# A change to a kernel

A Trainium2 kernel in raw Bass. Each change is traced through the code before it is run; then its result is given, and at the end why.

## The inputs

From the reference program:

~~~python
D_MODEL = 1024
BATCH = 1
SEQ = 512
DEPTH = 1
MEM_LEN = 256
HG_HEADS = 4
HG_KEY_DIM = 128
HG_VAL_DIM = 128
HG_KW = HG_HEADS * HG_KEY_DIM
HG_VW = HG_HEADS * HG_VAL_DIM
HG_CHUNK = 64
ATT_Q_HEADS = 8
ATT_KV_HEADS = 2
ATT_GROUP = ATT_Q_HEADS // ATT_KV_HEADS
ATT_HEAD_DIM = 64
ATT_QW = ATT_Q_HEADS * ATT_HEAD_DIM
ATT_KVW = ATT_KV_HEADS * ATT_HEAD_DIM
WINDOW = 128
ATT_BLOCK = 128
ROPE_THETA = 500000.0
ROT_DIM = ATT_HEAD_DIM // 4
MEM_HEADS = 4
MEM_HEAD_DIM = D_MODEL // MEM_HEADS
D_FF = 2816
CONV_WIDTH = 3
NORM_EPS = 1e-6
IN_SPLITS = (HG_KW, HG_KW, HG_KW, HG_VW, HG_VW, ATT_QW, ATT_KVW, ATT_KVW, D_MODEL, D_MODEL)
IN_COLS = sum(IN_SPLITS)
SPLIT_IDX = [int(c) for c in np.cumsum(IN_SPLITS)[:-1]]
CHUNK = 64
Q_BLOCK = 128
EPS = 1e-6
MLA_HEADS = 8
MLA_NOPE = 64
MLA_ROPE = 32
MLA_V = 64
MLA_Q_RANK = 384
MLA_KV_RANK = 256
ROPE_BASE = 10000.0
MLA_WIDTH = MLA_HEADS * MLA_V
DSA_HEADS = 8
DSA_HEAD_DIM = 64
DSA_WIDTH = DSA_HEADS * DSA_HEAD_DIM
def setup_inputs(seed=0):
    out = dict(first_inputs(seed))
    for name, value in second_inputs(seed + 1).items():
        if name != "x":
            out[name + "_2"] = value
    return out
def setup_inputs(seed=0):
    import zlib
    import numpy as np
    out = dict(_drawn_inputs(seed))
    spreads = {}
    factors = {'norm_mix': 4.625,
     'lower_bounds': 3.299,
     'hg_norm': 6.87,
     'attn_sink': 8.0,
     'norm_mem': 8.0,
     'norm_mem_kv': 8.0,
     'norm_ffn': 3.68,
     'conv_b': 8.0,
     'final_norm': 2.766,
     'norm_g_2': 4.432,
     'g_q_lat_2': 8.0,
     'g_kv_lat_2': 8.0}
    for name, (base, spread) in spreads.items():
        noise = np.random.default_rng([zlib.crc32(name.encode()), seed]).standard_normal(out[name].shape)
        drawn = base * np.exp(spread * noise) if base else spread * noise
        out[name] = __import__('jax').numpy.asarray(drawn.astype(out[name].dtype))
    for name, factor in factors.items():
        out[name] = (out[name] * factor).astype(out[name].dtype)
    return out
~~~

## The kernel

This version passes the check below. Parts that the changes do not touch are left out, as marked.

~~~python
from contextlib import ExitStack
import numpy as np
import concourse.bass as bass
from concourse import mybir
F32, F32R, I32 = mybir.dt.float32, mybir.dt.float32r, mybir.dt.int32
ACT = mybir.ActivationFunctionType
ALU = mybir.AluOpType
AX = mybir.AxisListType
P = 128
S = 512
ST = S // P
D = 1024
# ... lines 13 to 18 left out
HG_HEADS = 4
HG_SCALE = 128 ** -0.5
LEVELS = 7
HALF = P // 2
# ... lines 23 to 28 left out
MEM_HEADS = 4
# ... lines 30 to 37 left out
REL_BUCKETS = 32
REL_MAX = 128
TOEP = 640
BLK = 8
RAW = 4
# ... lines 43 to 53 left out
STREAM = [
# ... lines 55 to 61 left out
    ("k_rope", [1]), ("z_a", [1] * 4), ("uq", [1, 0] * 3), ("ukv_k", [1, 0] * 2), ("ukv_v", [1, 0, 0, 0] * 2),
# ... lines 63 to 67 left out
for _name, _need in STREAM:
    FIRST[_name] = len(ENDS)
    for _k in _need:
        _slots += _k
        ENDS.append(_slots)
SLOTS = -(-_slots // RAW) * RAW
def running(table):
    at, n = {}, 0
    for name, count in table:
        at[name] = n
        n += count
# ... lines 79 to 83 left out
SPLIT, _ = running([("mix", DC), ("rec", 4), ("att", 4), ("merged", DC), ("memory", DC), ("mem", DC),
                    ("mem_out", DC), ("ffn", DC), ("hidden", FC), ("mix2", DC), ("q_lat", 3),
                    ("c_kv", 2), ("y_a", 4), ("y_b", 4), ("merged2", DC)])
NORMS = ["mix", "memory", "mem", "ffn", "final", "mix2", "q_lat", "c_kv", "out"]
CHUNKS = {n: {"q_lat": 3, "c_kv": 2}.get(n, DC) for n in NORMS}
SQUARE, _ = running([(n, CHUNKS[n]) for n in NORMS])
ADDED, _ = running([(n, CHUNKS[n] - 1) for n in NORMS])
TURNED, _ = running([(f"head{h}", 1) for h in range(HG_HEADS)] + [("v_a", 1)] + [(f"mem{h}", 2) for h in range(MEM_HEADS)]
                    + [("w_idx", 1), ("ukv_v", 4), ("v_b", 4)])
SILU, _ = running([("q_r", 4), ("g_r", 4), ("z_a", 4), ("z_b", 4)])
HALF_DONE, _ = running([("rec_mix", DC // 2), ("att_mix", DC // 2), ("uq", 3), ("ukv_k", 2), ("ukv_v", 2),
                        ("a_mix", DC // 2), ("b_mix", DC // 2)])
ROTATE, _ = running([("first", 5), ("second", 3)])
def band(i):
    return max(0, i - 1), min(ST, i + 2)
# ... lines 99 to 108 stand in the diff
for _n in ("mla", "dsa"):
# ... lines 110 to 120 stand in the diff
    return DSA_ITEMS[2 + x // 2] if x % 2 == 0 else (None, 0)
STEP_AT = [32 * i // 12 for i in range(12)]
def mix_steps(x):
# ... lines 124 to 137 stand in the diff
def build(nc, stream, xT, memT, pos, vecs, ident_d, const_r, const_a, const_d, sink_d, relb_d, gvec, x1_d, outT):
    with ExitStack() as ctx:
        def sem(name):
            return ctx.enter_context(nc.semaphore(name))
        top = [1152]
        def place(name, shape, dt=F32, at=None):
            size = 4 * int(np.prod(shape[1:]))
            off = -(-top[0] // 32) * 32 if at is None else at
            assert off + size <= 229344, (name, off + size)
            if at is None:
                top[0] = off + size
            return nc.alloc_sbuf_tensor_at(name, shape, dt, offset=off)
        hT0 = top[0]
# ... lines 151 to 153 left out
        ring = place("ring", [P, RAW, BLK * P])
# ... lines 155 to 159 left out
        sq0 = -(-top[0] // 32) * 32
        sq = place("sq", [P, 2, S])
        sums0 = -(-top[0] // 32) * 32
# ... lines 163 to 168 left out
        stat = place("stat", [P, 4, 8])
        lbs = place("lbs", [P, 64])
        sinks = place("sinks", [P, 8])
# ... lines 172 to 197 left out
        top[0] = gla0
# ... lines 199 to 202 left out
        wx0 = top[0]
# ... lines 204 to 212 left out
        top[0] = OVER
# ... lines 214 to 225 left out
        assert top[0] <= wx0 + 4 * DC * S
        top[0] = OVER
# ... lines 228 to 233 left out
        top[0] = OVER
        cD = place("cD", [P, COLS_D])
        selm = place("selm", [P, 9 * P])
        wtok = place("wtok", [P, ST, IDX_HEADS])
# ... lines 238 to 249 stand in the diff
        ckv = place("ckv", [P, 2, S])
        qlH = place("qlH", [P, 3, S], F32R)
# ... lines 252 to 264 stand in the diff
        kp = place("kp", [P, S])
        ki = place("ki", [P, S])
        kiz = place("kiz", [P, 4, S])
        top[0] = b0
# ... lines 269 to 271 left out
        zb = place("zb", [P, 4, S], at=hT0 + 16 * S)
        top[0] = d0
        toep = place("toep", [P, 4, S])
# ... lines 275 to 281 stand in the diff
        mg2H = place("mg2H", [P, DC, S], F32R, at=late0 + 4 * 8 * S)
        pair = [ctx.enter_context(nc.psum_tensor(f"pair{i}", [P, 2 * S], F32)) for i in range(4)]
        def bank(b):
            return pair[b // 2][:, S * (b % 2):S * (b % 2) + S]
# ... lines 286 to 292 left out
        def c_d(name, a, b):
            return cD[:, AT_D[name] + a:AT_D[name] + b]
# ... lines 295 to 304 left out
        ld_late = [sem(f"ld_late{h}") for h in range(4)]
# ... lines 306 to 309 left out
        dve_own = sem("dve_own")
# ... lines 311 to 320 left out
        kiz_made, kpz_made = sem("kiz_made"), sem("kpz_made")
# ... lines 322 to 325 left out
        a_sc, a_max, a_neg, a_exp, a_prob, a_turn, a_pt, a_pv = (
# ... lines 327 to 333 left out
        def _(sp):
# ... lines 335 to 337 left out
            for r in range(RAW):
                if r == 1:
                    sp.wait_ge(ld_x[-1], 16)
                sp.dma_start(ring[:, r, :], slots[0, r]).then_inc(landed[r], 16)
            with sp.Fori(0, SLOTS // RAW - 1) as n:
                for r in range(RAW):
                    sp.wait_ge(split_done, RAW * n + r + 1)
                    sp.dma_start(ring[:, r, :], slots[n + 1, r]).then_inc(landed[r], 16)
        @block.gpsimd
        def _(pool):
# ... lines 348 to 350 left out
            def split(r, turn_, n, used):
# ... lines 352 to 355 left out
                pool.tensor_scalar(wH[:, r % SPL, :], ring[:, r, :], 1.0, 0.0, ALU.mult, ALU.add).then_inc(high_done, 1)
# ... lines 357 to 365 left out
        def _(pe):
            mm = nc.tensor.matmul
# ... lines 368 to 374 left out
            def norm_sum(name, width=S):
# ... lines 376 to 378 left out
                mm(bank(7)[:, :width], ones[:, :], sums[:, :width], start=True, stop=True).then_inc(sum_done, 1)
# ... lines 380 to 433 left out
            def rotate(name, n, src, raw, perm, at=None):
# ... lines 435 to 442 left out
                mm(out, perm, src, start=True, stop=True).then_inc(rot_done, 1)
# ... lines 444 to 458 left out
            def recurrence(beside):
# ... lines 460 to 495 left out
                def tile_scores(h, i):
# ... lines 497 to 506 left out
                    mm(pair[3][:, P * LEVELS:], kfb[:, cs], qT[:, h, cs], start=True, stop=True).then_inc(sc_done, 1)
# ... lines 508 to 539 left out
                beside(0, 0)
                for h in range(HG_HEADS):
# ... lines 542 to 545 left out
                    beside(h, 1)
                    tile_decays(h, 2)
                    tile_scores(h, 1)
                    if more:
                        beside(h, 2)
# ... lines 551 to 558 left out
                    else:
                        beside(h, 3 if more else 2)
# ... lines 561 to 565 left out
                    if not more:
                        beside(h, 3)
                    if more:
                        tile_decays(h + 1, 0)
                    beside(h, 4)
                    if more:
                        beside(h + 1, 0)
# ... lines 573 to 589 stand in the diff
                    pe.wait_ge(a_prob, u + 1)
                    if x >= 2:
                        pe.wait_ge(a_pt, u - 1)
                    for t in range(b - a):
# ... lines 594 to 624 stand in the diff
                    return
                half = k % 4 - 2
                out = open_bank(FIRST[stage] + k)
# ... lines 628 to 633 left out
            def head_rows(h):
                return slice(64 * (h % 2), 64 * (h % 2) + 64)
# ... lines 636 to 642 left out
            def head_beside(h, j):
                if h + 2 < HG_HEADS:
                    head_step(h + 2, j)
                elif h + 2 == HG_HEADS and j < 4:
                    project("q_a", j, 1, n_parts)
                elif h + 1 == HG_HEADS:
                    if j == 1:
                        project("k_a", 0, 1, n_parts)
                    if j < 2:
                        for c in (2 * j, 2 * j + 1):
                            rotate("first", c, qa[:, c, :], FIRST["q_a"] + c, c_a("perm", 0, P), q_turn(c))
                    elif j == 2:
                        project("v_a", 0, 1, n_parts)
                    elif j == 3:
                        turn_chunk("v_a", 0, 1, TURNED["v_a"])
                        rotate("first", 4, ka[:, :], FIRST["k_a"], c_a("perm", 0, P), FIRST["k_turn"])
                    elif j == 4:
# ... lines 660 to 663 left out
            mm(bank(3), ones[:, :], kk[:, 0, HG_HEADS - 1, :], start=True, stop=True).then_inc(o_sum, 1)
            project("g_rest", 1, 2, n_parts)
            rec, att = parts(recH, recL, 4), parts(attH, attL, 4)
# ... lines 667 to 670 left out
            def window_terms(h, i, keys):
                rows = slice(64 * (h // 4), 64 * (h // 4) + 64)
                return [(qa[rows, h % 4, P * i:P * i + P], ka[rows, keys])]
            def window_value(h, t, bk):
                rows = slice(64 * (h // 4), 64 * (h // 4) + 64)
# ... lines 676 to 698 left out
            pe.wait_ge(nl_made, SPLIT["memory"] + DC)
# ... lines 700 to 723 left out
            mm(bank(6), ones[:, :], sums2[:, :], start=True, stop=True).then_inc(sum_done, 1)
            pe.wait_ge(ld_d, 32)
            rows = slice(0, REL_BUCKETS)
            mm(bank(4)[0:8, :], relb[:, :], c_d("onehot", 0, S)[rows, :], start=True, stop=True)
            mm(bank(5)[0:8, :TOEP - S], relb[:, :], c_d("onehot", S, TOEP)[rows, :], start=True, stop=True).then_inc(gv_done, 1)
# ... lines 729 to 741 left out
            for n in range(3 * IDX_HEADS):
# ... lines 743 to 747 left out
                mm(bank(2 + n % 2)[:, :P * (i + 1)], qi[:, h // 4, P * i:P * i + P], kiz[:, h % 4, :P * (i + 1)],
                   start=True, stop=True).then_inc(t_sc, 1)
            pe.wait_ge(t_relu, 3 * IDX_HEADS)
            rotate("second", 0, kp[:, :], FIRST["k_rope"], c_d("perm", 0, P))
            ql, ck = parts(qlH, qlL, 3), parts(ckH, ckL, 2)
            pe.wait_ge(nl_made, SPLIT["c_kv"] + 2)
            halves("uq", lambda s: 2 * s, 3, 3, ql)
            halves("ukv_k", lambda s: 2 * s, 2, 2, ck)
            for c in range(2):
                rotate("second", 1 + c, qp[:, c, :], FIRST["uq"] + 4 + c, c_d("perm", 0, P))
            def dsa_product(stage, j):
                if stage == "v_b":
                    values(stage, j)
                elif stage is not None:
                    project(stage, j, 1, n_parts)
# ... lines 763 to 765 left out
            halves("ukv_v", lambda s: 4 * s, 2, 2, ck, turn_pair)
            for item in DSA_ITEMS[:2]:
                dsa_product(*item)
# ... lines 769 to 776 stand in the diff
                dsa_product(*item)
            ya, yb = parts(yaH, yaL, 4), parts(ybH, ybL, 4)
            past_phase()
            mix_step("a_mix", 0, ya)
            mix_step("a_mix", 1, ya)
            pe.wait_ge(phase, 3 * n_phase[0])
            def dsa_terms(h, i, keys):
                return [(qb[head_rows(h), h // 2, P * i:P * i + P], kb[head_rows(h), h // 2, keys])]
            attention("dsa", dsa_terms, lambda h, t, bk: (vB[:, t, 64 * h:64 * h + 64], head_rows(h)), dx, dPT,
# ... lines 786 to 793 left out
        def _(act):
            A = nc.scalar.activation
# ... lines 796 to 800 left out
            def product(stage, c):
                g = FIRST[stage] + c
                per = {"uq": 2, "ukv_k": 2, "ukv_v": 4}.get(stage)
                if per is not None and c % per == 0:
                    act.wait_ge(half_done, HALF_DONE[stage] + c // per + 1)
# ... lines 806 to 808 left out
            def copy_out(stage, c, dst, cols=None, scale=1.0):
                b, free = product(stage, c)
                A(dst, b if cols is None else cols(b), ACT.Copy, scale=scale).then_inc(free, 1)
            def squares(name, x, ready, width=S, chunks=None):
                for c in range(CHUNKS[name]) if chunks is None else chunks:
# ... lines 814 to 820 left out
                    A(sq[:, a % 2, :width] if c else sums[:, :width], x[:, c, :], ACT.Square).then_inc(sq_made, 1)
            def deviation(name, width=S):
# ... lines 823 to 826 left out
                A(std[:, :width], bank(7)[:, :width], ACT.Sqrt, scale=1.0 / (P * CHUNKS[name]), bias=EPS).then_inc(std_made, 1)
# ... lines 828 to 841 left out
            def high(name, c, dst, width=S):
                k = SPLIT[name] + c
                act.wait_ge(nt_made, k + 1)
                A(dst, nt[:, k % 2, :width], ACT.Copy).then_inc(nh_made, 1)
# ... lines 846 to 848 left out
            def sigmoids(stage, chunks):
                for c in chunks:
                    b, _ = product(stage, c)
# ... lines 852 to 854 left out
                    A(sgb[:, y % 2, :], b, ACT.Sigmoid).then_inc(sg_made, 1)
            def head_out(h, j):
                stage = f"head{h}"
                if j < 2:
                    b, free = product(stage, j)
                    A(kk[:, j, h, :], b, ACT.Sigmoid).then_inc(free, 1)
                elif j == 2:
                    b, _ = product(stage, j)
                    if h:
                        out_of_bank(act, FIRST[f"head{h - 1}"] + 2)
                    A(sgb[:, h % 2, :], b, ACT.Sigmoid).then_inc(sg_made, 1)
# ... lines 866 to 869 left out
            def recurrence(beside):
                two = [x[:, :].rearrange("p (b t) -> p b t", b=2) for x in pair]
                def logs(h):
                    act.wait_ge(f_made, h + 1)
                    A(lf[:, :, :], lf[:, :, :], ACT.Ln).then_inc(lf_made, 1)
                def logs_high(h):
                    act.wait_ge(lf_turned, h + 1)
                    A(lftH[:, :, :, :].rearrange("p d t k -> p (d t k)"), pair[1][:, :], ACT.Copy).then_inc(lh_made, 1)
# ... lines 878 to 906 left out
                A(sinA[:, :], sinA[:, :], ACT.Sin).then_inc(tables, 1)
                act.wait_ge(angle_c, 1)
                A(cosA[:, :], cosA[:, :], ACT.Sin, bias=float(np.pi / 2)).then_inc(tables, 1)
                beside(0, 0)
                for h in range(HG_HEADS):
# ... lines 912 to 914 left out
                    beside(h, 1)
# ... lines 916 to 919 left out
                    beside(h, 2)
# ... lines 921 to 923 left out
                    beside(h, 3)
                    if more:
                        decays(n + UNITS + 1, LQ)
                    beside(h, 4)
                    if more:
                        beside(h + 1, 0)
                    if not more:
                        act.wait_ge(o_sum, 1)
                        A(kk[:, 1, 0, :], bank(3), ACT.Sqrt, scale=1.0 / P, bias=EPS)
                        A(kk[:, 1, 1:h, :], two[2], ACT.Sqrt, scale=1.0 / P, bias=EPS).then_inc(o_std, 1)
                    act.wait_ge(o_done, h + 1)
                    A(kk[:, 0, h, :], bank(2), ACT.Square).then_inc(o_sq, 1)
                    A(qT[:, h, :], bank(2), ACT.Copy).then_inc(o_out, 1)
            def last_deviation():
                act.wait_ge(o_sum, 2)
# ... lines 939 to 968 stand in the diff
                            high(kind["out"], c, dst[:, c, :])
            def mix_out(stage, k, sg, before=None):
                if k % 4 < 2:
                    c, ring = 2 * (k // 4) + k % 4, sg.shape[1]
                    y = 4 * (c // 2) + 2 + c % 2
                    if c >= ring:
                        out_of_bank(act, FIRST[stage] + y - 2 * ring)
                    elif before is not None:
                        out_of_bank(act, FIRST[before] + y + 2 * (DC - ring))
                    bk, free = product(stage, k)
                    A(sg[:, c % ring, :], bk, ACT.Sigmoid).then_inc(free, 1)
            def merge(stage, sg, dst, name, before, beside=lambda p: None):
                for k in range(16):
                    mix_out(stage, k, sg, before)
                    if k % 4 == 1:
                        beside(k // 4)
# ... lines 985 to 998 left out
            act.dma_start(sinks[:, :], sink_d.partition_broadcast(P)).then_inc(ld_a, 16)
# ... lines 1000 to 1002 left out
            A(lbs[:, 16:32], lbs[:, 16:32], ACT.Exp).then_inc(lb_exp, 1)
# ... lines 1004 to 1019 left out
            for c in range(4):
# ... lines 1021 to 1025 left out
                A(gs[:, c, :], gr[:, c, :], ACT.Sigmoid).then_inc(sg_made, 1)
# ... lines 1027 to 1029 left out
            attention("window", wx, wPT, attH, sink=True,
                      beside=lambda x: [mix_out("rec_mix", k, sgA) for k in mix_steps(x)])
            barrier()
            act.dma_start(memx[:, :, :], memT).then_inc(ld_mem, 16)
            merge("att_mix", sgA, mgH, "merged", "rec_mix",
                  lambda p: squares("memory", memx, lambda c: act.wait_ge(ld_mem, 16), MEM, (2 * p, 2 * p + 1)))
# ... lines 1036 to 1038 left out
            def mem_out(h, j):
# ... lines 1040 to 1069 left out
            for j in range(FC):
# ... lines 1071 to 1073 left out
                A(sgb[:, j % 2, :], cv[:, j % 2, :], ACT.Sigmoid).then_inc(fsg_made, 1)
# ... lines 1075 to 1077 left out
            for c in range(DC):
                for n, total in ((0, sums), (1, sums2)):
# ... lines 1080 to 1089 left out
                    A(sq[:, a % 2, :] if c else total[:, :], hT[:, c, :], ACT.Square).then_inc(sq_made, 1)
# ... lines 1091 to 1093 left out
            A(std[:, :], sums2[:, :], ACT.Sqrt, scale=1.0 / D, bias=EPS * EPS).then_inc(std_made, 1)
            act.wait_ge(r_made, NORMS.index("final") + 1)
            A(std[:, :], bank(7), ACT.Sqrt, scale=1.0 / D, bias=EPS).then_inc(std_made, 1)
# ... lines 1097 to 1105 left out
            A(gv[:, :S], bank(4)[0:8, :], ACT.Copy).then_inc(gv_out, 1)
            A(gv[:, S:], bank(5)[0:8, :TOEP - S], ACT.Copy).then_inc(gv_out, 1)
# ... lines 1108 to 1122 left out
            for n in range(3 * IDX_HEADS):
# ... lines 1124 to 1129 left out
                A(rl[:, n % 2, :w], bank(2 + n % 2)[:, :w], ACT.Relu, scale=IDX_SCALE).then_inc(t_relu, 1)
            for c in range(6):
                copy_out("uq", c, qn[:, c, :] if c < 4 else qp[:, c - 4, :])
            for c in range(4):
                copy_out("ukv_k", c, kn[:, c, :])
# ... lines 1135 to 1142 left out
            act.dma_start(gvec, gv[:, None, :].broadcast_to([8, P, TOEP])).then_inc(st_gvec, 16)
            def dsa_copy(stage, j):
                if stage in ("q_b", "k_b"):
                    copy_out(stage, j, (qb if stage == "q_b" else kb)[:, j, :])
                elif stage == "v_b":
                    value_out(stage, j, vB)
                elif stage == "z_b":
                    sigmoids(stage, [j])
            for item in DSA_ITEMS[:2]:
                dsa_copy(*item)
            attention("mla", dx, dPT, yaH, beside=lambda x: dsa_copy(*dsa_item(x)))
            for item in DSA_ITEMS[-2:]:
                dsa_copy(*item)
            barrier()
            act.wait_ge(st_gvec, 16)
            def load_bias(h, done):
                act.dma_start(toep[:, h % 4, :], bass.AP(gvec.tensor, h * P * TOEP + P - 1, [[TOEP - 1, P], [1, S]])).then_inc(done, 16)
            for h in range(4):
                load_bias(h, ld_toep)
            mix_out("a_mix", 0, sgD)
            mix_out("a_mix", 1, sgD)
            def dsa_beside(x):
                h = x // ST
                if x % ST == ST - 1 and h < 4:
                    load_bias(h + 4, ld_late[h])
                for k in mix_steps(x):
                    mix_out("a_mix", k, sgD)
            attention("dsa", dx, dPT, ybH, beside=dsa_beside)
            barrier()
            act.dma_start(hT[:, :, :], x1_d).then_inc(ld_x1, 16)
            merge("b_mix", sgD, mg2H, "merged2", "a_mix")
            norm("out", hT, residual("out2"))
# ... lines 1175 to 1179 left out
        def _(dve):
# ... lines 1181 to 1239 left out
            def rotate(name, n, x, cos, sin, at=None):
# ... lines 1241 to 1245 left out
                V.tensor_tensor(sgb[:, m % 2, :], partners, sin, ALU.mult).then_inc(read, 1)
# ... lines 1247 to 1276 left out
            def recurrence():
# ... lines 1278 to 1282 left out
                def keys(h):
# ... lines 1284 to 1299 left out
                def tile(h, i):
# ... lines 1301 to 1305 left out
                    for l in range(LEVELS):
# ... lines 1307 to 1309 left out
                        ls, xs = slice(HALF * l, HALF * l + HALF), slice(P * l, P * l + P)
# ... lines 1311 to 1352 left out
                for h in range(HG_HEADS):
# ... lines 1354 to 1377 left out
                    else:
                        rotate("first", 4, ka[:, :], cosA[:, :], sinA[:, :], FIRST["k_turn"])
# ... lines 1380 to 1398 left out
                                                   op0=ALU.mult, op1=ALU.add))
                        src = out
                    V.tensor_scalar(out[:, :], out[:, :], lo, hi, ALU.max, ALU.min).then_inc(done, 1)
# ... lines 1402 to 1409 stand in the diff
                    w, st = P * (b - a), stat[:, u % 4, :]
                    dve.wait_ge(a_sc, u + 1)
                    if x >= 4:
                        dve.wait_ge(a_turn, u - 3)
                    sx, src, by = x_buf[:, u % 4, :w], bank(2 + u % 2)[:, :w], scale
                    if bias is not None:
                        own(V.scalar_tensor_tensor(out=sx, in0=src, scalar=scale, in1=bias(h, i),
                                                   op0=ALU.mult, op1=ALU.add))
                        src, by = sx, 1.0
                    V.tensor_tensor_reduce(out=sx, in0=src, in1=mask(i), scale=by, scalar=LOWEST, op0=ALU.add,
                                           op1=ALU.max, accum_out=st[:, 0:1]).then_inc(a_max, 1)
                    dve.wait_ge(a_max, u + 1)
                    if sink:
                        V.tensor_scalar(st[:, 1:2], st[:, 0:1], sinks[:, h:h + 1], -1.0, ALU.max, ALU.mult).then_inc(a_neg, 1)
                    else:
                        V.tensor_scalar(st[:, 1:2], st[:, 0:1], -1.0, None, ALU.mult).then_inc(a_neg, 1)
                def normalise(x):
                    (h, i), u = units[x], u0 + x
                    a, b = kind["keys"](i)
                    px, st = x_buf[:, u % 4, :P * (b - a)], stat[:, u % 4, :]
                    dve.wait_ge(a_exp, u + 1)
                    total = st[:, 2:3]
                    if sink:
                        own(V.tensor_tensor(st[:, 4:5], st[:, 2:3], st[:, 3:4], ALU.add))
# ... lines 1434 to 1459 stand in the diff
            def mix_pair(stage, p, sg, use):
                for c in (2 * p, 2 * p + 1):
                    out_of_bank(dve, FIRST[stage] + 4 * p + c % 2)
# ... lines 1463 to 1472 left out
            def merge(stage, sg, mt, add, name, hi, lo, beside=lambda p: None):
# ... lines 1474 to 1480 left out
                for p in range(DC // 2):
                    beside(p)
# ... lines 1483 to 1508 left out
            attention("window", wx, ATT_SCALE, band_mask, attH, attL, sink=True,
                      beside=lambda x: [first_branch("rec_mix", p, sgA, mtA) for p in mix_pairs(x)])
# ... lines 1511 to 1589 left out
            for g in range(4):
                V.tensor_scalar(kiz[:, g, :], ki[:, :], c_d("group", g, g + 1), None, ALU.mult).then_inc(kiz_made, 1)
# ... lines 1592 to 1602 left out
            for n in range(3 * IDX_HEADS):
# ... lines 1604 to 1611 left out
                V.scalar_tensor_tensor(out=acc, in0=rl[:, n % 2, :w], scalar=wtok[:, i, h:h + 1],
                                       in1=acc if h else c_d("causal", S - w, S),
                                       op0=ALU.mult, op1=ALU.add).then_inc(t_acc, 1)
            dve.wait_ge(t_acc, 3 * IDX_HEADS)
            def top_keys(i, rnd):
# ... lines 1617 to 1619 left out
                if rnd == TOPK // 8 - 1:
                    own(V.tensor_scalar(acc, acc, 0.9 * TAKEN, NEG, ALU.is_gt, ALU.mult))
            for c in (2, 3):
# ... lines 1623 to 1630 stand in the diff
                rotate("second", 1 + c, qp[:, c, :], c_d("cos", 0, S), c_d("sin", 0, S))
            for r in range(TOPK // 8 // 2, TOPK // 8):
                top_keys(1, r)
            barrier()
            def causal_mask(i):
                return c_d("causal", S - P * (i + 1), S)
# ... lines 1637 to 1639 left out
            def mla_beside(x):
                top_keys(2 + x // 16, x % 16)
                dsa_gate(*dsa_item(x))
            attention("mla", dx, MLA_SCALE, causal_mask, yaH, yaL, gate=za, beside=mla_beside)
            for item in DSA_ITEMS[-2:]:
                dsa_gate(*item)
# ... lines 1646 to 1651 left out
            def head_bias(h, i):
                if h >= 4 and i == 0:
                    dve.wait_ge(ld_late[h - 4], 16)
                return toep[:, h % 4, S - P * (i + 1):]
            attention("dsa", dx, ATT_SCALE, top_mask, ybH, ybL, gate=zb, bias=head_bias,
                      beside=lambda x: [first_branch("a_mix", p, sgD, mtD) for p in mix_pairs(x)])
            first_branch("a_mix", 3, sgD, mtD)
            barrier()
            merge("b_mix", sgD, mtD, addD, "merged2", mg2H, mg2L)
# ... lines 1661 to 1665 left out
def level_constants():
# ... lines 1667 to 1686 left out
    out["level"] = masks.reshape(P, -1)
    return out
def rotary_partners(group, half):
    m = np.zeros((P, P), np.float32)
    for g in range(0, P, group):
# ... lines 1692 to 1695 left out
def constants_a():
    c = level_constants()
    c["perm"] = rotary_partners(64, ROT_HALF)
    q, k = np.arange(P)[:, None], np.arange(3 * P)[None, :] - P
    c["band"] = np.where(np.abs(q - k) <= 128, 0.0, NEG)
    c["all"] = np.ones((P, P))
    return [np.concatenate([np.asarray(c[n], np.float32) for n, _ in table], 1) for table in (CONST_R, CONST_A)]
def constants_d():
    c = {"perm": rotary_partners(32, 16)}
    freqs = np.float32(10000.0) ** (-np.arange(16, dtype=np.float32) / np.float32(16))
    angle = np.arange(S, dtype=np.float32)[None, :] * freqs[np.arange(P) % 16][:, None]
    c["cos"], c["sin"] = np.cos(angle), np.sin(angle)
    q, k = np.arange(P)[:, None], np.arange(S)[None, :] - (S - P)
    c["causal"] = np.where((k < 0) | (k // 64 <= q // 64), 0.0, NEG)
    rel = np.arange(TOEP) - (S - 1)
# ... lines 1711 to 1713 left out
    far = np.minimum(exact + far.astype(np.float32).astype(np.int32), nb - 1)
    bucket = (rel > 0) * nb + np.where(n < exact, n, far)
    onehot = np.zeros((P, TOEP), np.float32)
# ... lines 1717 to 1722 stand in the diff
    x = w.reshape(k // P, P, n // P, P).transpose(2, 1, 0, 3).reshape(n // P, P, k)
    if pad_to is not None:
        x = np.concatenate([x, np.zeros((n // P, P, pad_to - k), w.dtype)], 2)
    return x
def wide(w):
    return np.concatenate([w, np.zeros((w.shape[0], P - w.shape[1]), w.dtype)], 1)
def weight_stream(a):
    SLOT = BLK * P
    def per_slot(x, count):
        n, p, k = x.shape
        x = x.reshape(n // count, count, p, k).transpose(0, 2, 1, 3).reshape(n // count, p, count * k)
        return np.concatenate([x, np.zeros((n // count, p, SLOT - count * k), x.dtype)], 2)
    def mixed(gate, branch):
        g, y = blocks(gate), blocks(branch)
        g = g.reshape(DC // 2, 2, P, SLOT)
        y = y.reshape(DC // 2, 2, P, SLOT // 2).transpose(0, 2, 1, 3).reshape(DC // 2, 1, P, SLOT)
        return np.concatenate([g, y], 1).reshape(-1, P, SLOT)
# ... lines 1740 to 1742 left out
    q_a = q_a.reshape(D, 2, 4, 64).transpose(0, 2, 1, 3).reshape(D, 512)
    br_att = a["w_br_att"][0].reshape(2, 4, 64, D).transpose(1, 0, 2, 3).reshape(512, D)
    mem_k, mem_v = np.split(a["w_mem_kv"][0], 2, 1)
    up, gate = (blocks(x) for x in np.split(a["w_up"][0], 2, 1))
    w2 = a["w_in_2"][0]
# ... lines 1748 to 1754 stand in the diff
        "g_first": blocks(g_r[:, :P]), "g_rest": blocks(g_r[:, P:]),
        "q_a": blocks(q_a), "k_a": blocks(k_a), "v_a": blocks(v_a),
        "rec_mix": mixed(gate_r, a["w_br_rec"][0]), "att_mix": mixed(gate_a, br_att),
        "mix_out": blocks(a["w_mix_out"][0]),
        "mem_o": blocks(a["w_mem_o"][0]),
        "up": np.stack([gate, up], 1).reshape(-1, P, SLOT),
        "down": blocks(a["w_down"][0], 3 * SLOT).reshape(DC, P, 3, SLOT).transpose(0, 2, 1, 3).reshape(-1, P, SLOT),
        "q_idx": blocks(q_idx), "k_idx": blocks(np.tile(k_idx, (1, 4))), "w_idx": blocks(wide(w_idx)),
        "q_lat": blocks(q_lat), "c_kv": blocks(c_kv), "k_rope": blocks(np.tile(k_rope, (1, 4))),
        "uq": per_slot(blocks(uq), 2), "ukv_k": per_slot(blocks(ukv_k), 2), "ukv_v": per_slot(blocks(ukv_v), 2),
# ... lines 1765 to 1767 left out
    for h in range(HG_HEADS):
        cs = slice(P * h, P * h + P)
        parts[f"head{h}"] = np.concatenate([blocks(w[:, cs]) for w in (fz_f, fz_b, q_r, i_r)], 0)
    for h in range(MEM_HEADS):
        cs = slice(256 * h, 256 * h + 256)
        parts[f"mem{h}"] = np.concatenate([blocks(w[:, cs]) for w in (mem_k, mem_v, a["w_mem_q"][0])], 0)
    out = [parts[name] for name, need in STREAM if sum(need)]
    n = sum(len(x) for x in out)
    return np.concatenate(out + [np.zeros((SLOTS - n, P, SLOT), np.float32)], 0)
def columns(x):
    return np.asarray(x).reshape(-1, P).T
def feature_vectors(a):
    inv = np.zeros((P, 1), np.float32)
    freq = (1.0 / (np.float32(ROPE_THETA) ** (np.arange(0, 16, 2, dtype=np.float32) / np.float32(16)))).astype(np.float32)
# ... lines 1782 to 1784 left out
    conv = a["conv_w"][0].reshape(3, FC, P).transpose(2, 1, 0).reshape(P, 3 * FC)
    lower = a["lower_bounds"].reshape(2, 2, HG_HEADS, P).transpose(3, 0, 1, 2).reshape(P, 16)
    named = {n: columns(a[n]) for n, _ in [("norm_mix", 0), ("norm_mem", 0), ("norm_mem_kv", 0), ("norm_ffn", 0),
                                            ("final_norm", 0), ("norm_g_2", 0), ("final_g_2", 0), ("g_q_lat_2", 0),
                                            ("g_kv_lat_2", 0), ("hg_norm", 0), ("conv_b", 0)]}
    named.update(conv_w=conv, lower=lower, inv_freq=inv)
    return np.concatenate([named[n] for n in VEC], 1)
# ... lines 1792 to 1815 left out
~~~

## The check

Each version is built for the chip and then run in the instruction-level simulator with its race detector on. The run must end, and the outputs must be finite and agree with the reference within bounds. A version can fail by a data race, a semaphore race, a deadlock, NaN or inf, wrong values, a read of memory that it has not written, or a refusal by the build. The simulator fills memory that was never written with NaN and refuses most reads of bytes that still belong to an earlier tile. The race detector takes semaphore waits and drains, with what follows from them, as order. Queue order serves between TensorE's matmuls and transposes, except in the row-tile case below; on another engine it does not order a compute instruction's write after an earlier compute instruction's read, whatever the distance. It also counts as data races, when nothing orders them, two engines on one PSUM bank and 32-partition quadrant, reads included; two matmuls from different row tiles of one tiling mode into one bank and quadrant; and two Pool instructions in which different Q7 cores both read or both write the same 16 partitions, the cores being counted from each operand's start partition. A wait on an engine's compute instruction covers its earlier compute instructions. Most reads of SBUF or PSUM bytes last written under another tensor's name are refused, padding included.

## Change 1, to the kernel above

~~~diff
--- before.py
+++ after.py
@@ -99,10 +99,10 @@
 def causal(i):
     return 0, i + 1
 KINDS = {
-    "window": dict(heads=[0, 4, 1, 5, 2, 6, 3, 7], keys=band, per_round=8, banks=1, out="att"),
-    "memory": dict(heads=list(range(MEM_HEADS)), keys=lambda i: (0, 2), per_round=4, banks=2, out="mem_out"),
-    "mla": dict(heads=list(range(8)), keys=causal, per_round=8, banks=1, out="y_a"),
-    "dsa": dict(heads=list(range(8)), keys=causal, per_round=8, banks=1, out="y_b"),
+    "window": dict(heads=[0, 4, 1, 5, 2, 6, 3, 7], keys=band, per_round=8, banks=1, out="att", group=2),
+    "memory": dict(heads=list(range(MEM_HEADS)), keys=lambda i: (0, 2), per_round=4, banks=2, out="mem_out", group=1),
+    "mla": dict(heads=list(range(8)), keys=causal, per_round=8, banks=1, out="y_a", group=2),
+    "dsa": dict(heads=list(range(8)), keys=causal, per_round=8, banks=1, out="y_b", group=2),
 }
 KINDS["window"]["serves"] = [(1, slice(0, S)), (0, slice(0, 2 * P)), (2, slice(P, S)), (3, slice(2 * P, S))]
 KINDS["memory"]["serves"] = [(0, slice(0, S)), (1, slice(0, S))]
@@ -110,11 +110,12 @@
     KINDS[_n]["serves"] = [(t, slice(P * t, S)) for t in range(ST)]
 _u = 0
 for _k in KINDS.values():
-    _k["units"] = [(h, i) for h in _k["heads"] for i in range(ST)]
+    _g = _k["group"]
+    _k["units"] = [(_k["heads"][j + w], i) for j in range(0, len(_k["heads"]), _g) for i in range(ST) for w in range(_g)]
+    _k["place"] = [j + w for j in range(0, len(_k["heads"]), _g) for i in range(ST) for w in range(_g)]
     _k["first"], _k["first_head"] = _u, _u // ST
     _u += len(_k["units"])
-for _n, _k in KINDS.items():
-    _k["ring"] = 2 if _n in ("window", "memory") else 1
+    _k["lags"] = (3, 5, 7) if _g == 1 else (1, 2, 3)
 DSA_ITEMS = [("q_b", c) for c in range(4)] + [("k_b", c) for c in range(4)] + [("v_b", j) for j in range(8)] + [
     ("z_b", c) for c in range(4)]
 def dsa_item(x):
@@ -124,14 +125,14 @@
     return [2 + STEP_AT.index(x)] if x in STEP_AT else []
 def mix_pairs(x):
     return [k // 4 for k in mix_steps(x) if k % 4 == 3]
-NORM_LAG, TURN_LAG, PV_LAG, OUT_LAG = 1, 3, 5, 7
+NORM_LAG = 1
 VEC, VEC_COLS = running([
     ("norm_mix", 8), ("norm_mem", 8), ("norm_mem_kv", 8), ("norm_ffn", 8), ("final_norm", 8),
     ("norm_g_2", 8), ("final_g_2", 8), ("g_q_lat_2", 3), ("g_kv_lat_2", 2), ("hg_norm", 4),
     ("conv_w", 3 * FC), ("conv_b", FC), ("lower", 16), ("inv_freq", 1)])
 CONST_R = [("Qf", LQ), ("Qb", LQ), ("Kf", LQ), ("Kb", LQ), ("Pf", P), ("Uf", P), ("Pb", P), ("Ub", P), ("all", P)]
 CONST_A = [("level", 8 * P), ("perm", P), ("band", 3 * P)]
-CONST_D = [("perm", P), ("cos", S), ("sin", S), ("causal", S), ("onehot", TOEP), ("group", 4)]
+CONST_D = [("perm", P), ("cos", S), ("sin", S), ("causal", S), ("onehot", TOEP), ("group", 4), ("parity", 2)]
 AT_R, COLS_R = running(CONST_R)
 AT_A, COLS_A = running(CONST_A)
 AT_D, COLS_D = running(CONST_D)
@@ -238,12 +239,13 @@
         gv = place("gv", [8, TOEP])
         relb = place("relb", [REL_BUCKETS, 8])
         best = place("best", [P, 8])
+        rl0 = -(-top[0] // 32) * 32
         rl = place("rl", [P, 2, S])
         late0 = top[0]
         yaH = place("yaH", [P, 4, S], F32R)
         yaL = place("yaL", [P, 4, S], F32R)
         dx = place("dx", [P, 4, S])
-        dPT = place("dPT", [P, 1, ST, S])
+        dPT = place("dPT", [P, 2, ST, S])
         d0 = top[0]
         top[0] = late0
         qlat = place("qlat", [P, 3, S])
@@ -252,13 +254,13 @@
         qlL = place("qlL", [P, 3, S], F32R)
         ckH = place("ckH", [P, 2, S], F32R)
         ckL = place("ckL", [P, 2, S], F32R)
-        qi = place("qi", [P, 2, S], at=d0 + 4 * (4 + 2 + 4 + 4 + 4 + 4 + 6) * S)
+        qi = place("qi", [P, 2, S], at=d0 + 4 * (4 + 2 + 4 + 2 + 4 + 4 + 6) * S)
         assert top[0] <= d0
         top[0] = d0
         qn = place("qn", [P, 4, S])
         qp = place("qp", [P, 2, S])
         kn = place("kn", [P, 4, S])
-        kpz = place("kpz", [P, 4, S])
+        kpz = place("kpz", [P, 2, S])
         vA = place("vA", [P, ST, S])
         za = place("za", [P, 4, S])
         b0 = top[0]
@@ -275,7 +277,7 @@
         ybH = place("ybH", [P, 4, S], F32R)
         ybL = place("ybL", [P, 4, S], F32R)
         mtD = place("mtD", [P, DC, S])
-        sgD = place("sgD", [P, 2, S])
+        sgD = place("sgD", [P, 2, S], at=rl0)
         assert top[0] <= b0
         addD = place("addD", [P, 2, S], at=d0)
         mg2L = place("mg2L", [P, DC, S], F32R, at=b0)
@@ -573,17 +575,23 @@
                     output(h)
             def attention(name, terms, value, probs, turned, beside=lambda x: None, after=lambda: None):
                 kind = KINDS[name]
-                units, u0, n = kind["units"], kind["first"], len(kind["units"])
+                units, u0, n, group = kind["units"], kind["first"], len(kind["units"]), kind["group"]
                 per, banks, k0 = kind["per_round"], kind["banks"], SPLIT[kind["out"]]
-                def scores(x):
-                    (h, i), u = units[x], u0 + x
-                    a, b = kind["keys"](i)
-                    if x >= 2:
-                        pe.wait_ge(a_max, u - 1)
-                    pairs = terms(h, i, slice(P * a, P * b))
-                    for t, (w, m) in enumerate(pairs):
-                        last = mm(bank(2 + u % 2)[:, :P * (b - a)], w, m, start=t == 0, stop=t == len(pairs) - 1)
-                    last.then_inc(a_sc, 1)
+                turn_lag, pv_lag, _ = kind["lags"]
+                def scores(s):
+                    xs = range(group * s, group * s + group)
+                    if xs[-1] >= 2:
+                        pe.wait_ge(a_max, u0 + xs[-1] - 1)
+                    tiles = []
+                    for x in xs:
+                        a, b = kind["keys"](units[x][1])
+                        tiles.append((bank(2 + (u0 + x) % 2)[:, :P * (b - a)], terms(*units[x], slice(P * a, P * b))))
+                    count = len(tiles[0][1])
+                    for t in range(count):
+                        for out, pairs in tiles:
+                            last = mm(out, *pairs[t], start=t == 0, stop=t == count - 1)
+                            if t == count - 1:
+                                last.then_inc(a_sc, 1)
                 def turn_probs(x):
                     (h, i), u = units[x], u0 + x
                     a, b = kind["keys"](i)
@@ -594,31 +602,34 @@
                         cs = slice(P * t, P * t + P)
                         last = nc.tensor.transpose(bank(4 + u % 2)[:, cs], probs[:, u % 4, cs], ident[:, :])
                     last.then_inc(a_turn, 1)
-                def weigh(j):
-                    h = kind["heads"][j]
-                    rnd = ST * j // per
-                    pe.wait_ge(a_pt, u0 + ST * (j + 1))
+                def weigh(js):
+                    rnd = ST * js[0] // per
+                    pe.wait_ge(a_pt, u0 + ST * (js[-1] + 1))
                     ahead = 2 if banks == 1 else 1
-                    if ST * j % per == 0 and rnd >= ahead:
+                    if ST * js[0] % per == 0 and rnd >= ahead:
                         pe.wait_ge(nt_made, k0 + banks * (rnd - ahead + 1))
                     for bk in range(banks):
                         out = bank(6 + (rnd % 2 if banks == 1 else bk))
                         for n_t, (t, qs) in enumerate(kind["serves"]):
-                            w, rows = value(h, t, bk)
-                            last = mm(out[rows, qs], w, turned[:, j % kind["ring"], t, qs], start=n_t == 0,
-                                      stop=n_t == len(kind["serves"]) - 1)
-                    last.then_inc(a_pv, 1)
-                for x in range(n + PV_LAG):
-                    if x < n:
-                        scores(x)
-                        beside(x)
-                    elif x == n:
+                            for j in js:
+                                w, rows = value(kind["heads"][j], t, bk)
+                                last = mm(out[rows, qs], w, turned[:, j % 2, t, qs], start=n_t == 0,
+                                          stop=n_t == len(kind["serves"]) - 1)
+                    last.then_inc(a_pv, len(js))
+                steps = n // group
+                for s in range(steps + pv_lag):
+                    if s < steps:
+                        scores(s)
+                        for x in range(group * s, group * s + group):
+                            beside(x)
+                    elif s == steps:
                         after()
-                    if 0 <= x - TURN_LAG < n:
-                        turn_probs(x - TURN_LAG)
-                    y = x - PV_LAG
+                    y = group * (s - pv_lag) + group - 1
                     if y >= 0 and units[y][1] == ST - 1:
-                        weigh(y // ST)
+                        weigh(kind["place"][y + 1 - group:y + 1])
+                    if 0 <= s - turn_lag < steps:
+                        for x in range(group * (s - turn_lag), group * (s - turn_lag) + group):
+                            turn_probs(x)
             def mix_step(stage, k, branch):
                 if k % 4 < 2:
                     project(stage, k, 1, n_parts)
@@ -769,8 +780,9 @@
             barrier()
             def mla_terms(h, i, keys):
                 qs = slice(P * i, P * i + P)
-                return [(qn[head_rows(h), h // 2, qs], kn[head_rows(h), h // 2, keys]),
-                        (qp[:, h // 4, qs], kpz[:, h % 4, keys])]
+                rows = head_rows(h)
+                return [(qn[rows, h // 2, qs], kn[rows, h // 2, keys]),
+                        (qp[rows, h // 4, qs], kpz[rows, h // 2 % 2, keys])]
             attention("mla", mla_terms, lambda h, t, bk: (vA[:, t, 64 * h:64 * h + 64], head_rows(h)), dx, dPT,
                       lambda x: dsa_product(*dsa_item(x)))
             for item in DSA_ITEMS[-2:]:
@@ -939,30 +951,37 @@
                 A(kk[:, 1, HG_HEADS - 1, :], bank(3), ACT.Sqrt, scale=1.0 / P, bias=EPS).then_inc(o_std, 1)
             def attention(name, probs, turned, dst, sink=False, beside=lambda x: None):
                 kind = KINDS[name]
-                units, u0, n = kind["units"], kind["first"], len(kind["units"])
+                units, u0, n, group = kind["units"], kind["first"], len(kind["units"]), kind["group"]
                 per, banks = kind["per_round"], kind["banks"]
-                for x in range(n + OUT_LAG + 2):
-                    if x < n:
-                        (h, i), u = units[x], u0 + x
-                        a, b = kind["keys"](i)
-                        st = stat[:, u % 4, :]
-                        act.wait_ge(a_neg, u + 1)
-                        if sink:
-                            A(st[:, 3:4], sinks[:, h:h + 1], ACT.Exp, bias=st[:, 1:2])
-                        px = probs[:, u % 4, :P * (b - a)]
-                        A(px, px, ACT.Exp, bias=st[:, 1:2], accum_out=st[:, 2:3]).then_inc(a_exp, 1)
-                        beside(x)
-                    y = x - TURN_LAG
-                    if 0 <= y < n:
-                        (h, i), u = units[y], u0 + y
-                        a, b = kind["keys"](i)
-                        act.wait_ge(a_turn, u + 1)
-                        j = y // ST
-                        if i == 0 and j >= kind["ring"]:
-                            act.wait_ge(a_pv, kind["first_head"] + j - kind["ring"] + 1)
-                        A(turned[:, j % kind["ring"], a:b, P * i:P * i + P],
-                          bank(4 + u % 2)[:, :P * (b - a)].rearrange("p (t q) -> p t q", q=P), ACT.Copy).then_inc(a_pt, 1)
-                    y = x - OUT_LAG - 1
+                turn_lag, _, out_lag = kind["lags"]
+                def exponents(x):
+                    (h, i), u = units[x], u0 + x
+                    a, b = kind["keys"](i)
+                    st = stat[:, u % 4, :]
+                    act.wait_ge(a_neg, u + 1)
+                    if sink:
+                        A(st[:, 3:4], sinks[:, h:h + 1], ACT.Exp, bias=st[:, 1:2])
+                    px = probs[:, u % 4, :P * (b - a)]
+                    A(px, px, ACT.Exp, bias=st[:, 1:2], accum_out=st[:, 2:3]).then_inc(a_exp, 1)
+                def turned_probs(x):
+                    (h, i), u, j = units[x], u0 + x, kind["place"][x]
+                    a, b = kind["keys"](i)
+                    act.wait_ge(a_turn, u + 1)
+                    if i == 0 and j >= 2:
+                        act.wait_ge(a_pv, kind["first_head"] + j - j % group - (2 - group))
+                    A(turned[:, j % 2, a:b, P * i:P * i + P],
+                      bank(4 + u % 2)[:, :P * (b - a)].rearrange("p (t q) -> p t q", q=P), ACT.Copy).then_inc(a_pt, 1)
+                steps = n // group
+                for s in range(steps + out_lag + 2):
+                    if s < steps:
+                        for x in range(group * s, group * s + group):
+                            exponents(x)
+                        for x in range(group * s, group * s + group):
+                            beside(x)
+                    if 0 <= s - turn_lag < steps:
+                        for x in range(group * (s - turn_lag), group * (s - turn_lag) + group):
+                            turned_probs(x)
+                    y = group * (s - out_lag - 1) + group - 1
                     if 0 <= y < n and y % per == per - 1:
                         for bk in range(banks):
                             c = (y // per) * banks + bk
@@ -1402,8 +1421,9 @@
             def attention(name, x_buf, scale, mask, hi, lo, bias=None, sink=False, gate=None,
                           beside=lambda x: None):
                 kind = KINDS[name]
-                units, u0, n = kind["units"], kind["first"], len(kind["units"])
+                units, u0, n, group = kind["units"], kind["first"], len(kind["units"]), kind["group"]
                 per, banks = kind["per_round"], kind["banks"]
+                out_lag = kind["lags"][2]
                 def row_max(x):
                     (h, i), u = units[x], u0 + x
                     a, b = kind["keys"](i)
@@ -1434,26 +1454,30 @@
                         total = st[:, 4:5]
                     own(V.reciprocal(st[:, 5:6], total))
                     V.tensor_scalar(px, px, st[:, 5:6], None, ALU.mult).then_inc(a_prob, 1)
-                for x in range(n + OUT_LAG + 3):
-                    if x < n:
-                        row_max(x)
-                    if 0 <= x - NORM_LAG < n:
-                        normalise(x - NORM_LAG)
-                    if x < n:
-                        beside(x)
-                    y = x - OUT_LAG
+                steps = n // group
+                for s in range(steps + out_lag + 3):
+                    if s < steps:
+                        for x in range(group * s, group * s + group):
+                            row_max(x)
+                    if 0 <= s - NORM_LAG < steps:
+                        for x in range(group * (s - NORM_LAG), group * (s - NORM_LAG) + group):
+                            normalise(x)
+                    if s < steps:
+                        for x in range(group * s, group * s + group):
+                            beside(x)
+                    y = group * (s - out_lag) + group - 1
                     if 0 <= y < n and y % per == per - 1:
                         rnd = y // per
                         for bk in range(banks):
                             c = rnd * banks + bk
                             out = open_split(kind["out"], c)
-                            dve.wait_ge(a_pv, kind["first_head"] + y // ST + 1)
+                            dve.wait_ge(a_pv, kind["first_head"] + (y + 1) // ST)
                             src = bank(6 + (rnd % 2 if banks == 1 else bk))
                             if gate is None:
                                 V.tensor_copy(out, src).then_inc(nt_made, 1)
                             else:
                                 V.tensor_tensor(out, src, gate[:, c, :], ALU.mult).then_inc(nt_made, 1)
-                    y = x - OUT_LAG - 2
+                    y = group * (s - out_lag - 2) + group - 1
                     if 0 <= y < n and y % per == per - 1:
                         for bk in range(banks):
                             low(kind["out"], (y // per) * banks + bk, hi, lo)
@@ -1623,8 +1647,8 @@
                 out_of_bank(dve, FIRST["z_a"] + c)
             rotate("second", 0, kp[:, :], c_d("cos", 0, S), c_d("sin", 0, S))
             dve.wait_ge(rotated, ROTATE["second"] + 1)
-            for g in range(4):
-                V.tensor_scalar(kpz[:, g, :], kp[:, :], c_d("group", g, g + 1), None, ALU.mult).then_inc(kpz_made, 1)
+            for g in range(2):
+                V.tensor_scalar(kpz[:, g, :], kp[:, :], c_d("parity", g, g + 1), None, ALU.mult).then_inc(kpz_made, 1)
             for r in range(TOPK // 8 // 2):
                 top_keys(1, r)
             for c in range(2):
@@ -1717,6 +1741,7 @@
     onehot[bucket, np.arange(TOEP)] = 1.0
     c["onehot"] = onehot
     c["group"] = np.arange(P)[:, None] // 32 == np.arange(4)[None, :]
+    c["parity"] = np.arange(P)[:, None] // 32 % 2 == np.arange(2)[None, :]
     return np.concatenate([np.asarray(c[n], np.float32) for n, _ in CONST_D], 1)
 def blocks(w, pad_to=None):
     k, n = w.shape
@@ -1748,7 +1773,7 @@
     cuts = np.cumsum([384, 256, 32, 512, 512, 512, 512, 512, 256, 32, 8, 1024])
     q_lat, c_kv, k_rope, z_a, q_b, k_b, v_b, z_b, q_idx, k_idx, w_idx, gate_a2, gate_b2 = np.split(w2, cuts, 1)
     uq = a["w_uq_2"][0].reshape(384, 8, 96)
-    uq = np.concatenate([uq[:, :, :64].reshape(384, 512), uq[:, :, 64:].reshape(384, 256)], 1)
+    uq = np.concatenate([uq[:, :, :64].reshape(384, 512), uq[:, [0, 2, 1, 3, 4, 6, 5, 7], 64:].reshape(384, 256)], 1)
     ukv = a["w_ukv_2"][0].reshape(256, 8, 128)
     ukv_k, ukv_v = ukv[:, :, :64].reshape(256, 512), ukv[:, :, 64:].reshape(256, 512)
     parts = {
~~~

### Trace

1. The hunks, in order.
   - KINDS gains `group` (2, 1, 2, 2). `units` interleaves two heads, `place` gives the head index, `lags` replaces three constants, and `ring` becomes a fixed 2.
   - CONST_D gains `parity`, 2 columns.
   - `dPT` grows from 1 to 2 slots, `kpz` shrinks from 4 to 2, `qi` gets a new offset, and `sgD` moves to `rl0`.
   - PE attention: scores in pairs (banks 2, 3), `weigh(js)` before `turn_probs`, `a_pv` raised by `len(js)`.
   - `mla_terms` uses 64 rows for the rotary part.
   - ACT attention: pair steps, and a new `a_pv` wait for `turned`.
   - DVE attention: pair steps and a new output wait.
   - `kpz` loop of 2, the `parity` host constant, and permuted `uq` rotary columns.

2. Space. One S row is 2048 bytes. `cD` goes from 9232 to 9240 bytes, and both round up to 9248, so `rl0` stays. `d0` was late0 + 16S and is now late0 + 20S. `b0 - d0` was 22S and is now 4+2+4+2+4+4 = 20S. `toep` 4, `ybH` 4, `ybL` 4 and `mtD` 8 make 20S, so `assert top[0] <= b0` holds exactly. `qi` lands at b0 + 6S, after `kp`, `ki` and `kiz`. The end grows by 4096 bytes. OVER is set in lines left out, so the absolute total cannot be formed.

3. Does `sgD` at `rl0` meet a live `rl`? The printed `rl` accesses are the 3*IDX_HEADS loops, which precede barriers on ACT and DVE. The first `mix_out("a_mix", 0, sgD)` follows the ACT barrier after "mla". The printed lines close this. `addD` at `d0` and `mg2H` over `dx` and the first half of `dPT` are used in the merge, behind another barrier.

4. Rotary operands. The permuted chunk 0 holds heads 0, 2, 1, 3 in 32-row groups. Head 2 takes rows 0 to 63 and `kpz` index 2//2%2 = 1, which keeps rows 32 to 63, the right ones. Head 1 takes rows 64 to 127 with index 0, which keeps 64 to 95. Head 7: chunk 1, index 1, rows 96 to 127. All match, and both terms of a head share one row tile. `kpz_made` now reaches 2. No printed line waits on it, and whether a left-out line waits for 4 cannot be seen.

5. Score banks. In a pair, w = 0 goes to bank 2 and w = 1 to bank 3. For both mla/dsa and window order [0,4,1,5,...], the w = 0 head sits on rows 0 to 63 and the w = 1 head on 64 to 127. Different row tiles therefore always use different banks. At s = 1, `xs[-1]` = 3 and the wait is `a_max >= u0 + 2`, which frees both banks.

6. Probability ring and progress. Step s of DVE does row_max(2s, 2s+1), needing `a_turn` of units 2s-4 and 2s-3. PE turned those in step s-1. PE then turns 2(s-1) and 2(s-1)+1 in step s, after `a_prob`, which DVE gives in step s after the row maxima that scores(s) feed. ACT exponents come before its turned copies. No cycle appears. STEP_AT = 0,2,5,8,10,13,16,18,21,24,26,29 puts at most one mix step in a pair step, so each bank is freed in an earlier step.

7. `turned` slots. Place 2 (units 8, 10, ...) is first copied at ACT step 5, after `a_pv >= first_head + 2`. PE weighs the pair 0, 1 when 2(s-2)+1 = 7, so s = 5, before its turn of units 8 and 9. `weigh` waits for `a_pt` u0+8, reached at ACT step 4. No deadlock. For group 1, the wait is first_head + j - 1, which covers head j-2. The output waits: y = 7 gives first_head + 2. In memory, y = 3 gives first_head + 1.

8. `weigh` interleaves two accumulation groups in one bank. The two heads write partitions 0 to 63 and 64 to 127. The Trainium skill's PSUM page says bits are cleared per bank and written quadrants, so each `start` leaves the other group alone. Both contract over all 128 rows, so they are not different row tiles.

9. `last.then_inc(a_pv, len(js))` raises a compute semaphore by 2. The overview of the Trainium skill says compute semaphores increment by 1. Whether the builder enforces this is not shown, so it stays a possible refusal.

10. The reordered units also reach code outside the hunks that indexes by x. `dsa_item`, `mix_steps` and `mla_beside` use x only as a time, with no head attached. `dsa_beside` does attach one: `h = x // ST`, `if x % ST == ST - 1 and h < 4: load_bias(h + 4, ld_late[h])`. Is head h finished at x = 4h+3? In the earlier order it was: units 0 to 3 were head 0, and ACT had waited for `a_neg` of unit 3.

11. The new dsa order is x = 0..7: (0,0), (1,0), (0,1), (1,1), (0,2), (1,2), (0,3), (1,3). At x = 3 head 0 still has units 4 and 6 to score. ACT step 1 runs exponents(2) and exponents(3), then `dsa_beside(3)` with h = 0. `load_bias(4, ld_late[0])` starts a DMA write of `toep[:, 0, :]`.

12. DVE step 2 calls row_max(4), head 0, i = 2. Its `scalar_tensor_tensor` takes `in1=bias(h, i)`, which is `toep[:, 0, S - 384:]`. Could a wait order the two? `head_bias` waits on `ld_late` only for `h >= 4 and i == 0`, so head 0 does not wait. Its other waits are `a_sc` u0+5 and `a_turn` u0+1, and neither covers the DMA. In the other direction, ACT issued the DMA after `a_neg` of unit 3, before anything of unit 4 was required. The pair is unordered in both directions.

13. Unit 6 repeats it with `toep[:, 0, 0:]`. At x = 7, `load_bias(5)` is safe, since both heads 0 and 1 have finished their maxima. At x = 11, h = 2, `load_bias(6)` overwrites slot 2 while head 2 still has units 12 and 14. At x = 15, head 3 is done. Two of the four late loads therefore race, and head 0 or 2 may also take the bias of head 4 or 6.

14. Weighing. The race on `toep` slot 0 is present on every schedule, because no semaphore relates the DMA to units 4 and 6. Possible wrong values are its consequence, and the race detector reports the access itself. Less certain are the increment by 2, a hidden `kpz_made` wait of 4 and the unseen space total. The phases before dsa show no fault in the printed lines. The forecast is a data race between the late bias DMA and the DVE bias read.

Verdict before the run: it fails with a data race (chance of passing: 4 in 100).

### Result

The version failed with a data race.

~~~text
RaceCondition: Single-core race (core 0)
READ(toep_153) without proper synchronization with prior op WRITE(toep_153) that updates ld_late0 to 16, but this READ only waited on ld_late0 >= 0. The prior op is SDMA packets on HWDGE queue of Activation (qActDynamicHW) engines 0,1,2,3,4,5,6,7,8,9,10,11,12,13,14,15 (#15 on engine 0).
Prior Instruction I-9215 : ACT DMACopy out=[dt.float32@toep_153_set:[[2048, 128], [1, 512]]] in=[dt.float32@gvec_set+327807:[[639, 128], [1, 512]]] queue=qActDynamicHW mode=Copy oob_is_err=True cce_op=AluOpType.bypass single_packet=False ant_dge_precooked=True  update:S[ld_late0]+=16
Current Instruction I-12426 : DVE TensorScalarPtr wait:S[a_turn]>=81 out=[dt.float32@dx_131_set:[[2048, 128], [1, 384]]] in=[dt.float32@pair1_set:[[1024, 128], [1, 384]], 0.125, dt.float32@toep_153_set+128:[[2048, 128], [1, 384]]] op0=AluOpType.mult reverse0=False op1=AluOpType.add reverse1=False apply_transpose=False is_tensor_scalar_addr=False is_scalar_tensor_tensor=True is_tensor_tensor_scan=False negate_second_output=False  update:S[dve_own]++1
~~~

## Trying a fix

Steps 11 and 12 found it: I-9215 is `load_bias(4, ld_late[0])` at x = 3, and I-12426, with `a_turn` >= 81, is unit 84, x = 4, head 0. Loads must await the pair's maxima; a wait for head 0 would take head 4's bias. Step 13's slot 2 likewise.

~~~diff
--- before.py
+++ after.py
@@ -1182,7 +1182,7 @@
             mix_out("a_mix", 1, sgD)
             def dsa_beside(x):
-                h = x // ST
-                if x % ST == ST - 1 and h < 4:
-                    load_bias(h + 4, ld_late[h])
+                if x % (2 * ST) == 2 * ST - 1 and x < 4 * ST:
+                    for h in (x // ST - 1, x // ST):
+                        load_bias(h + 4, ld_late[h])
                 for k in mix_steps(x):
                     mix_out("a_mix", k, sgD)
~~~

At x = 7 ACT has waited for `a_neg` of units 6 and 7, so slots 0 and 1 are read out; x = 15 does the same for slots 2 and 3. Heads 4 and 5 start at x = 16, heads 6 and 7 at x = 24, each behind its `ld_late` wait, which still receives 16 once. No space or count changes. The remaining risk is a fault later in dsa or the merge, which the first race hid; the phases before it ran. Chance of passing: 92 in 100.

The patched version passed the check.

The patched version passed, which confirms that both pairs of late loads now follow the maxima of the heads whose slots they take; it was not run on a chip. The patch cures the fault. The loads for heads 4 and 6 move from x = 3 and 11 to x = 7 and 15, an overlap that slots 0 and 2 could not allow. The interleaving of heads stays whole, and the printed lines show no other late refill to mend.

## Why change 1 failed

The refill of a slot must be ordered after its last reader, here by a wait; the code and the message give this rule. In the kernel before the change, x = 4h + 3 was the last unit of head h, so the `a_neg` wait that ACT had just made covered every bias read of head h, the last ones before the refill. The architecture page of the Trainium skill calls unsynced concurrent access to the same memory a real hazard, so a chip run could give head 0 or head 2 the wrong bias (not run).

The trace in hindsight. The forecast of the trace was right. Steps 11 and 12 decided it, and they hold.

Step 13's second pair, `load_bias(6)` against units 12 and 14, recounts correctly. The failing run stopped before it could be reported, and the patched version no longer has it.

The patched version keeps `last.then_inc(a_pv, len(js))`, the `kpz_made` count of 2 and the 4096-byte growth. Its pass closes step 9's doubt, step 4's hidden wait and step 2's missing total for this check. Steps 2 and 4 had marked those as resting on left-out lines.

To carry over. When a change reorders a unit list, recheck each callback that turns the step number into a head or buffer slot. For every refill, find the slot's last reader in the new order and the wait or other order that puts the refill after it.
